# A change to a kernel

A Trainium2 kernel in raw Bass. Each change is traced through the code before it is run; then its result is given, and at the end why.

## The inputs

From the reference program:

~~~python
D_MODEL = 2048
BATCH = 1
SEQ = 256
DEPTH = 1
SSM_GROUP = 16
SSM_WIDTH = D_MODEL // 2
SSM_GROUPS = SSM_WIDTH // SSM_GROUP
SSM_STATE = 64
DT_MIN = 0.001
DT_MAX = 0.1
N_HEADS = 16
QK_NOPE = 128
QK_ROPE = 64
V_HEAD = 128
Q_LORA = 512
KV_LORA = 512
ROPE_THETA = 10000.0
BLOCK_Q = 128
N_BRANCHES = 2
GATE_WIDTH = N_BRANCHES * D_MODEL
IN_WIDTH = SSM_WIDTH + Q_LORA + KV_LORA + QK_ROPE + GATE_WIDTH
D_FF = -(-8 * D_MODEL // (3 * 256)) * 256
DEEPNORM_ALPHA = (2.0 * DEPTH) ** 0.25
DEEPNORM_BETA = (8.0 * DEPTH) ** -0.25
LN_EPS = 1e-5
RMS_EPS = 1e-6
kernel_name = "hybrid_s5_mla_gated_deepnorm"
~~~

The reference program's inputs, by name, type and shape:

~~~text
x: float32 [1, 256, 2048]
positions: int32 [1, 256]
w_in: float32 [1, 2048, 6208]
ssm_lambda_re: float32 [1, 64, 64]
ssm_lambda_im: float32 [1, 64, 64]
ssm_log_dt: float32 [1, 64]
ssm_b_re: float32 [1, 64, 64, 16]
ssm_b_im: float32 [1, 64, 64, 16]
ssm_c_re: float32 [1, 64, 16, 64]
ssm_c_im: float32 [1, 64, 16, 64]
ssm_d: float32 [1, 64, 16]
w_glu: float32 [1, 1024, 4096]
q_norm_g: float32 [1, 512]
w_uq: float32 [1, 512, 3072]
kv_norm_g: float32 [1, 512]
w_ukv: float32 [1, 512, 4096]
w_out: float32 [1, 2048, 2048]
ln1_g: float32 [1, 2048]
ln1_b: float32 [1, 2048]
w_ffn_gate: float32 [1, 2048, 5632]
w_ffn_up: float32 [1, 2048, 5632]
w_ffn_down: float32 [1, 5632, 2048]
ln2_g: float32 [1, 2048]
ln2_b: float32 [1, 2048]
~~~

## The kernel

This version passes the check below. Parts that the changes do not touch are left out, as marked.

~~~python
from contextlib import ExitStack
import numpy as np
import concourse.bass as bass
from concourse import mybir
P = 128
TOK = 256
D = 2048
SSM_W, LORA, ROPE, HEADS = 1024, 512, 64, 16
GROUP, STATE = 16, 64
D_FF = 5632
ALPHA = 2.0 ** 0.25
LN_EPS, RMS_EPS = 1e-5, 1e-6
SM_SCALE = 1.0 / (192.0 ** 0.5)
KT = D // P
FT = D_FF // P
UT = SSM_W // P
CT = LORA // P
SLAB = 8 * P
RING = 4
# ... lines 20 to 22 left out
NC = TOK // STEP
# ... lines 24 to 33 left out
FFN_PER, FFN_TURNS = 8, FT // 2
DOWN0 = FFN0 + FFN_PER * FFN_TURNS
DOWN_PER = 22
# ... lines 37 to 42 left out
C_ID, C_MASK, C_T, C_ONES, C_INVF, C_HALFPI, C_RMSEPS, C_LNEPS = 0, 128, 384, 640, 768, 769, 770, 771
# ... lines 44 to 56 left out
POOL_HEAD = (10, 13, 16, 19)
DVE_HEAD = tuple(k for k in range(HEAD_PER) if k != HEAD_HOLE and k not in POOL_HEAD)
N_DVE, N_POOL = len(DVE_HEAD), len(POOL_HEAD)
LO_HEAD = HEAD0
# ... lines 61 to 67 left out
class Steps:
    def __init__(self, eng, sem):
        self.eng, self.sem, self.base, self.n = eng, sem, 0, 0
    def __call__(self, ins):
        ins.then_inc(self.sem, 1)
        self.n += 1
    def wait(self):
        self.eng.wait_ge(self.sem, self.base + self.n)
# ... lines 76 to 81 left out
def build(nc, slabs, x, pos, consts, cols, ssm, ssm_b, ssm_c, ln_rows, out):
    with ExitStack() as ctx:
        def sem(name):
            return ctx.enter_context(nc.semaphore(name))
        base = 16512
        def at(name, off, shape, dt=F32):
            return nc.alloc_sbuf_tensor_at(name, shape, dt, offset=off)
        o = base
        raw = at("raw", o, [P, RING, SLAB]); o += RING * SLAB * 4
        whi = at("whi", o, [P, RING, SLAB], F32R); o += RING * SLAB * 4
# ... lines 92 to 98 stand in the diff
        start = at("start", o, [P, 8]); o += 32
        a0 = o
        xT = at("xT", a0, [P, KT, 2, TOK], F32R)
        rows = at("rows", a0, [P, 2, D])
        gb = at("gb", a0 + 16384, [P, 2, D])
        a1 = a0 + 32768
        cT = at("cT", a1, [P, 2 * CT, 2, TOK], F32R)
        prod = at("prod", a1 + 16384, [P, 4, PT * NC])
        wpad = at("wpad", a1 + 16384, [P, 2, PT, P])
        cosT = at("cosT", a1 + 24576, [P, PT, NC])
        sinT = at("sinT", a1 + 26624, [P, PT, NC])
        states = at("states", a1 + 28672, [P, 2, PT * NC])
        wtmpC = at("wtmpC", a1 + 24576, [P, 4, (STEP - 1) * PT * GROUP])
        mixT = at("mixT", a1, [P, KT, 2, TOK], F32R)
        hT = at("hT", a1, [P, KT, 2, TOK], F32R)
        a2 = a1 + 32768
        kmat = at("kmat", a2, [P, PT, P])
        tmp = at("tmp", a2, [P, 4, TOK])
        a3 = a2 + 4096
        act = at("act", a3, [P, FT, 2, TOK], F32R)
        o = a3
        mla = at("mla", o, [P, KT, TOK])
        xrow = at("xrow", o, [P, 2, D]); o += 16384
# ... lines 122 to 135 left out
        cP = at("cP", o, [P, PAIRS, 2, GROUP]); o += 4096
        prob = at("prob", o, [P, 384]); o += 1536
        probT = at("probT", o, [P, 384]); o += 1536
        ropecs = at("ropecs", o, [P, 2, TOK]); o += 2048
        sp = at("ssm_small", o, [P, 12, PAIRS]); o += 1536
        power = at("power", o, [P, 2, 5, PAIRS]); o += 1280
        d4 = at("d4", o, [P, 4, UT]); o += 128
# ... lines 143 to 148 stand in the diff
        ang = at("ang", a2 + 1024, [P, 3, TOK])
        squares = at("squares", a1 + 24576, [P, 8, TOK])
        rinv = at("rinv", a2, [P, 2, TOK])
# ... lines 152 to 158 stand in the diff
        hi_ready, lo_dve, lo_pool, slab_used = sem("hi_ready"), sem("lo_dve"), sem("lo_pool"), sem("slab_used")
        half_done, row_free = sem("half_done"), sem("row_free")
        tile_free = [sem(f"tile_free{b}") for b in range(2)]
        rope_read, glu_a_read = sem("rope_read"), sem("glu_a_read")
        in_x = [sem(f"in_x{n}") for n in range(4)]
        in_ident, in_cst, in_ssm, in_small, in_rows, in_gb = sem("in_ident"), sem("in_cst"), sem("in_ssm"), sem("in_small"), sem("in_rows"), sem("in_gb")
        out_stored = sem("out_stored")
        dve_step, act_step = sem("dve_step"), sem("act_step")
        xt_psum, xt_hi, xt_lo = sem("xt_psum"), sem("xt_hi"), sem("xt_lo")
        ssm_exp, ssm_phase, ssm_trig = sem("ssm_exp"), sem("ssm_phase"), sem("ssm_trig")
        rope_phase, rope_trig = sem("rope_phase"), sem("rope_trig")
        sq_ready, ss_psum, rms_root, c_ready, c_hi, c_lo = (sem(n) for n in (
            "sq_ready", "ss_psum", "rms_root", "c_ready", "c_hi", "c_lo"))
        phase_ready, trig_ready, bu_psum, rotated, states_ready = (
            sem(n) for n in ("phase_ready", "trig_ready", "bu_psum", "rotated", "states_ready"))
        pad_zero, u_zero, c_zero, k_zero, in_u, in_d, in_y = (sem(n) for n in (
            "pad_zero", "u_zero", "c_zero", "k_zero", "in_u", "in_d", "in_y"))
        b_base, c_base, b_powers, c_powers, wt_psum, wb_ready, k_psum, k_ready, y_psum, y_ready = (sem(n) for n in (
            "b_base", "c_base", "b_powers", "c_powers", "wt_psum", "wb_ready", "k_psum", "k_ready", "y_psum", "y_ready"))
        qk_ready, scores, max_ready, exp_done, prob_ready, pt_psum, pt_copied = (
            sem(n) for n in ("qk_ready", "scores", "max_ready", "exp_done", "prob_ready",
                             "pt_psum", "pt_copied"))
        o_psum, o_read, v_ready = sem("o_psum"), sem("o_read"), sem("v_ready")
        y_act, y_hi, y_lo = sem("y_act"), sem("y_hi"), sem("y_lo")
        glu_tanh, mix_sum, mix_hi, mix_lo = (sem(n) for n in (
            "glu_tanh", "mix_sum", "mix_hi", "mix_lo"))
        var_ready, root_ready, normed, h_psum, h_dve, h_act, h_hi, h_lo, h_rows = (sem(n) for n in (
# ... lines 186 to 193 stand in the diff
        @block.sync
        def _(sy):
            def load(at_dram, s, done, count):
                sy.wait_ge(done, count)
                sy.dma_start(raw[:, s:s + 1, :], slabs[bass.ds(at_dram, 1)].rearrange("a p n -> p a n")
                             ).then_inc(raw_ready[s], 16)
            def skip(s, done, count):
                sy.wait_ge(done, count)
                sy.sem_inc(raw_ready[s], 16)
# ... lines 203 to 205 left out
            def load_x(n):
                cut = slice(n * 512, (n + 1) * 512)
                sy.dma_start(xrow[:, :, cut], x_v[:, :, cut]).then_inc(in_x[n], 16)
            def first_slab(s):
                sy.dma_start(raw[:, s:s + 1, :], slabs[s:s + 1].rearrange("a p n -> p a n")
                             ).then_inc(raw_ready[s], 16)
            sy.dma_start(cst[:, 0:P], consts[:, 0:P]).then_inc(in_ident, 16)
# ... lines 213 to 218 left out
            sy.dma_start(sp[:, 0:3, :], ssm).then_inc(in_ssm, 16)
            sy.dma_start(cst[:, P:C_N], consts[:, P:C_N]).then_inc(in_cst, 16)
# ... lines 221 to 224 left out
            sy.dma_start(bpar[:], ssm_b).then_inc(in_small, 16)
            load(6, 2, lo_dve, 3)
            sy.dma_start(cP[:], ssm_c).then_inc(in_small, 16)
            sy.dma_start(col[:], cols).then_inc(in_small, 16)
            sy.dma_start(posi[:], pos.to_broadcast([P, TOK])).then_inc(in_small, 16)
            for b in range(STEP):
                for q in range(4):
                    sy.dma_start(d4[32 * b:32 * b + 32, q, :], cols[32 * q:32 * q + 32, P_D:P_D + UT]).then_inc(in_d, 16)
# ... lines 233 to 242 left out
            def shift(b):
                return 1 if b < STEP - 1 else 0
            def pieces(n):
                return [(p // 4, p % 4) for p in range(3 * n, 3 * n + 3 if n < 4 else 16)]
            def spread_u(n):
                if n == 0:
                    sy.wait_ge(u_zero, 2)
                    for e in range(2):
                        sy.wait_ge(tile_free[e], FREE0[e])
# ... lines 252 to 255 left out
            def gather_y(m0, m1, n):
                if n == 0:
                    sy.wait_ge(bu_psum, HG)
                    sy.wait_ge(y_ready, m1 + 1)
                for b, q in pieces(n):
                    j = (b + 1) % STEP
                    sy.dma_start(yb[32 * q:32 * q + 32, m0:m1, j, :],
                                 u4[32 * b:32 * b + 32, 4 * m0 + q:4 * m1:4, shift(b):shift(b) + NC]).then_inc(in_y, 16)
            def head_loads(i, spread=False, gather=False):
                for k in range(HEAD_PER):
                    before = k - RING - (RING if k - RING == HEAD_HOLE else 0)
                    if before < 0:
                        done, count = lo_dve, i * N_DVE + (LO_HEAD + before + 1)
                    elif before in POOL_HEAD:
                        done, count = lo_pool, i * N_POOL + (POOL_HEAD.index(before) + 1)
                    else:
                        done, count = lo_dve, i * N_DVE + (LO_HEAD + DVE_HEAD.index(before) + 1)
# ... lines 273 to 284 left out
            def rows_in(i):
                sy.wait_ge(slab_used, GLU0)
# ... lines 287 to 294 left out
            with sy.Fori(2, 4) as i:
# ... lines 296 to 298 left out
            with sy.Fori(0, 4) as i:
                for k in range(4):
                    load(i * 4 + (D_GLU0 + 16) + k, k, *late(i * 4 + (GLU0 + 16) + k))
                sy.dma_start(gb[:, :, bass.ds(i * 512, 512)],
                             ln_rows[0:1, :, bass.ds(i * 512, 512)].to_broadcast([P, 2, 512])).then_inc(in_gb, 16)
            with sy.Fori(0, 8) as i:
# ... lines 305 to 310 left out
            with sy.Fori(1, FFN_TURNS) as i:
                for k in range(FFN_PER):
                    load(i * FFN_PER + (D_FFN0 + k), k % RING, *late(i * FFN_PER + (FFN0 + k)))
            sy.wait_ge(h_rows, 16)
            sy.dma_start(gb[:], ln_rows[1:2].rearrange("a b n -> a (b n)").to_broadcast([P, 2 * D])
                         .rearrange("p (b n) -> p b n", b=2)).then_inc(in_gb, 16)
            with sy.Fori(0, DOWN_PER) as i:
                for k in range(4):
                    load(i * 4 + D_DOWN0 + k, k, *late(i * 4 + (DOWN0 + k)))
# ... lines 320 to 336 stand in the diff
                               ).then_inc(done, 1 + empty_after)
        @block.gpsimd
        def _(po):
            for c in (0, NC):
                nc.gpsimd.memset(u4[:, :, c:c + 1], 0.0).then_inc(u_zero, 1)
            nc.gpsimd.memset(ca[:], 0.0).then_inc(c_zero, 1)
            nc.gpsimd.memset(wpad[:], 0.0).then_inc(pad_zero, 1)
            for i in range(HG):
                if i:
                    po.wait_ge(y_psum, i)
# ... lines 347 to 359 stand in the diff
            def high(i, start, per, k, hole=(), empty=0):
                if k % per in hole:
                    return
                s = (start + k) % RING
                v = i * per + (start + k)
                if isinstance(i, int) and i == 0 and start + k < RING:
                    ac.wait_ge(raw_ready[s], 16)
                else:
                    ac.wait_ge(raw_ready[s], i * (16 * per // RING) + 16 * ((start + k) // RING + 1))
                    ac.wait_ge(slab_used, v - (RING - 1))
                while (k + 1 + empty) % per in hole:
                    empty += 1
                nc.scalar.activation(whi[:, s, :], raw[:, s, :], ACT.Copy).then_inc(hi_ready, 1 + empty)
            for k in range(8):
                ac.wait_ge(xt_psum, k + 1)
                nc.scalar.activation(xT[:, 2 * k:2 * k + 2, 0, :],
                                     ps[:, 2 + k % 6, :].rearrange("p (a t) -> p a t", a=2), ACT.Copy).then_inc(xt_hi, 1)
                if k == 3:
                    high(0, 0, FRONT_PER, 0)
            for k in (1, 2, 3):
                high(0, 0, FRONT_PER, k)
# ... lines 381 to 383 left out
            def front_copy(i, e, slot):
                ac.wait_ge(slab_used, i * 4 + 2 * e + 2)
                nc.scalar.activation(zT[:, bass.ds(slot, 1), :], ps[:, e:e + 1, 0:TOK], ACT.Copy).then_inc(tile_free[e], 1)
            def u_copy(m):
                e = (m + 1) % 2
                ac.wait_ge(slab_used, 2 * m + 20)
                nc.scalar.activation(ustage[:, m, :, :].rearrange("p j k -> p k j"),
                                     ps[:, e, 0:TOK].rearrange("p (k j) -> p k j", j=STEP), ACT.Copy).then_inc(tile_free[e], 1)
# ... lines 392 to 398 left out
            nc.scalar.activation(sp[:, 5, :], theta[:, 0:PAIRS], ACT.Sin, scale=TWO_PI).then_inc(ssm_trig, 1)
            st(nc.scalar.activation(sp[:, 6, :], theta[:, 0:PAIRS], ACT.Abs))
            st.wait()
            nc.scalar.activation(sp[:, 6, :], sp[:, 6, :], ACT.Sin, scale=-TWO_PI,
                                 bias=cst[:, C_HALFPI:C_HALFPI + 1]).then_inc(ssm_trig, 1)
# ... lines 404 to 414 left out
            nc.scalar.activation(ropecs[:, 0, :], ropecs[:, 0, :], ACT.Sin, scale=-1.0,
                                 bias=cst[:, C_HALFPI:C_HALFPI + 1]).then_inc(rope_trig, 1)
# ... lines 417 to 428 left out
            for n in range(2):
                ac.wait_ge(ss_psum, n + 1)
                nc.scalar.activation(rinv[:, n, :], ps[:, SC + n, 0:TOK], ACT.Sqrt, scale=1.0 / LORA,
                                     bias=cst[:, C_RMSEPS:C_RMSEPS + 1]).then_inc(rms_root, 1)
# ... lines 433 to 435 left out
            for m in range(8):
                ac.wait_ge(c_ready, m + 1)
                nc.scalar.activation(cT[:, m, 0, :], zT[:, m, :], ACT.Copy).then_inc(c_hi, 1)
# ... lines 439 to 451 left out
            def trig(n, part):
                if part == 0:
                    ac.wait_ge(phase_ready, n + 1)
                    nc.scalar.activation(sinT[:], cosT[:], ACT.Sin, scale=TWO_PI).then_inc(trig_ready, 1)
# ... lines 456 to 459 left out
                nc.scalar.activation(cosT[:], cosT[:], ACT.Sin, scale=-TWO_PI,
                                     bias=cst[:, C_HALFPI:C_HALFPI + 1]).then_inc(trig_ready, 1)
# ... lines 462 to 464 left out
            def y_high(m):
                ac.wait_ge(y_act, 1 if m < UT - 2 else 2)
                ac.wait_ge(y_psum, HG)
                nc.scalar.activation(yT[:, m, 0, :].rearrange("p (k j) -> p j k", j=STEP), yb[:, m], ACT.Copy).then_inc(y_hi, 1)
            def head_turn(i, last=False):
                def hp(k):
                    high(i, HEAD0, HEAD_PER, k, (HEAD_HOLE,))
                def latent(k, to, h):
                    if h % 2 == 0:
                        ac.wait_ge(half_done, i * 6 + (k + h // 2 + 1))
                    else:
                        ac.wait_ge(slab_used, i * HEAD_PER + (HEAD0 + k + h // 2 + 1))
                    nc.scalar.activation(to[:, h, :], ps[:, h % 2, 0:TOK], ACT.Copy).then_inc(tile_free[h % 2], 1)
# ... lines 478 to 492 left out
                def base():
                    ac.wait_ge(pad_zero, i + 1)
                    for g in range(2):
                        half = slice(64 * g, 64 * g + 64)
# ... lines 497 to 499 left out
                    for g in range(2):
                        half = slice(64 * g, 64 * g + 64)
# ... lines 502 to 519 left out
                def values_out():
                    for t in range(2):
                        if t == 0:
                            ac.wait_ge(half_done, i * 6 + 6)
                        else:
                            ac.wait_ge(slab_used, i * HEAD_PER + HEAD0 + 8)
                        nc.scalar.activation(vT[:, t, :], ps[:, TP + t, :], ACT.Copy).then_inc(v_ready, 1)
# ... lines 527 to 571 left out
            def gate_tanh(i, e):
                ac.wait_ge(slab_used, i * GLU_PER + (GLU0 + 2 * e + 2))
                nc.scalar.activation(tmpB[:, e, :], ps[:, 2 * e + 1, 0:TOK], ACT.Tanh, scale=0.5).then_inc(glu_tanh, 1)
            def mix_high(kt, e):
                ac.wait_ge(mix_sum, kt + 1)
                nc.scalar.activation(mixT[:, bass.ds(kt, 1), 0, :], tmpB[:, 4 + e:5 + e, :], ACT.Copy, scale=0.5).then_inc(mix_hi, 1)
# ... lines 578 to 591 left out
            def norm_root(t, count):
                ac.wait_ge(var_ready, count)
                nc.scalar.activation(rstd[:, t:t + 1], moments[:, t, 1:2], ACT.Sqrt, bias=cst[:, C_LNEPS:C_LNEPS + 1]
                                     ).then_inc(root_ready, 1)
# ... lines 596 to 607 left out
            def scale(k):
# ... lines 609 to 611 left out
                nc.scalar.activation(tmp[:, k % 4, :], ps[:, 2 + (k // 2) % 6, (k % 2) * TOK:(k % 2 + 1) * TOK], ACT.Identity,
                                     bias=col[:, P_B1 + k:P_B1 + k + 1], scale=col[:, P_G1 + k:P_G1 + k + 1]
                                     ).then_inc(h_act, 1)
            for k in range(KT):
                if k % 4 < 2:
                    scale(k + 2)
# ... lines 618 to 620 left out
                nc.scalar.activation(hT[:, k, 0, :], tmp[:, k % 4, :], ACT.Copy).then_inc(h_hi, 1)
                if k in (11, 13):
                    high(0, FFN0, FFN_PER, RING + (k - 11) // 2)
            def ffn_turn(i, first):
                for e in range(2):
                    if not (first and e == 0):
                        high(i, FFN0, FFN_PER, 4 * e + RING)
                        high(i, FFN0, FFN_PER, 4 * e + 1 + RING)
                    ac.wait_ge(row_free, i * 4 + 11 + 2 * e)
                    nc.scalar.activation(tmp[:, 1, :], tmp[:, 0, :], ACT.Silu).then_inc(ffn_silu, 1)
                    high(i, FFN0, FFN_PER, 4 * e + 2 + RING)
                    high(i, FFN0, FFN_PER, 4 * e + 3 + RING)
                    ac.wait_ge(ffn_prod, i * 2 + e + 1)
                    nc.scalar.activation(act[:, bass.ds(i * 2 + e, 1), 0, :], tmp[:, 3:4, :], ACT.Copy).then_inc(act_hi, 1)
# ... lines 635 to 650 stand in the diff
            def head_low(i, k):
                if k in POOL_HEAD:
                    pe.wait_ge(lo_pool, i * N_POOL + (POOL_HEAD.index(k) + 1))
                else:
                    pe.wait_ge(lo_dve, i * N_DVE + (LO_HEAD + DVE_HEAD.index(k) + 1))
            def late_low(v):
                pe.wait_ge(lo_dve, v + (LO_GLU - GLU0 + 1))
            def row_bank(m):
                pe.wait_ge(row_free, m + 1)
            def fold_tile(bank, s, b, src, kts, first, last):
                for n, kt in enumerate(kts):
                    hi = whi[:, s, (b + n) * P:(b + n + 1) * P]
                    lo = wlo[:, s, (b + n) * P:(b + n + 1) * P]
                    mm(ps[:, bank, 0:TOK], hi, src[:, kt, 0, :], start=(first and n == 0), stop=False)
                    mm(ps[:, bank, 0:TOK], hi, src[:, kt, 1, :], start=False, stop=False)
                    ins = mm(ps[:, bank, 0:TOK], lo, src[:, kt, 0, :], start=False,
                             stop=(last and n == len(kts) - 1))
                return ins
            def feature_tile(bank, s, b, src, kts, first, last):
                for n, kt in enumerate(kts):
                    hi = whi[:, s, (b + n) * P:(b + n + 1) * P]
                    lo = wlo[:, s, (b + n) * P:(b + n + 1) * P]
                    mm(ps[:, bank, :], hi, src[:, kt].rearrange("p a t -> p (a t)"),
                       start=(first and n == 0), stop=False)
# ... lines 675 to 687 stand in the diff
                pe.wait_ge(in_x[k // 2], 16)
                if k >= 6:
                    pe.wait_ge(xt_lo, k - 5)
                for a in range(2):
                    for t in range(2):
                        kt = 2 * k + a
                        ins = nc.tensor.transpose(ps[:, 2 + k % 6, a * TOK + t * P:a * TOK + (t + 1) * P],
                                                  xrow[:, t, kt * P:(kt + 1) * P], ident)
                ins.then_inc(xt_psum, 1)
            def front_half(i, e, h, empty_after=0):
                pe.wait_ge(lo_dve, i * 4 + (2 * e + h + 1))
                fold_tile(e, 2 * e + h, 0, xT, range(8 * h, 8 * h + 8), h == 0, h == 1
                          ).then_inc(slab_used, 1 + empty_after)
# ... lines 701 to 725 left out
            with pe.Fori(0, HG) as i:
# ... lines 727 to 729 left out
                def latent_tiles(k, n0, n_tiles, src0, extra=0):
                    head_low(i, k)
                    for b in range(n_tiles):
                        evicted(b % 2, n0 + b // 2)
                        ins = fold_tile(b % 2, k % RING, CT * b, cT, range(src0, src0 + CT), True, True)
                        if b < n_tiles - 1:
                            ins.then_inc(half_done, 1)
                    ins.then_inc(slab_used, 1 + extra)
# ... lines 738 to 766 left out
                def y_product():
                    pe.wait_ge(k_ready, i * 10 + 10)
                    pe.wait_ge(states_ready, i * 2 + 2)
                    for n in range(PT):
                        o_ = ps[:, YP, n * NC:(n + 1) * NC]
# ... lines 772 to 776 left out
                def score(h):
# ... lines 778 to 783 left out
                    for q, (c0, n) in enumerate(((0, P), (P, 2 * P))):
                        o_ = ps[:, SC, c0:c0 + n]
# ... lines 786 to 788 left out
                def turn_probs(h):
# ... lines 790 to 794 left out
                    nc.tensor.transpose(ps[:, TP, 2 * P:3 * P], prob[:, 2 * P:3 * P], ident).then_inc(pt_psum, 1)
# ... lines 796 to 803 left out
                def gate_half(n):
# ... lines 805 to 811 left out
                    ins.then_inc(slab_used, 1)
# ... lines 813 to 821 left out
                for h in range(2):
                    head_low(i, 6 + h)
                    for t in range(2):
                        ins = row_tile(TP + t, (6 + h) % RING, t, cT, range(CT + 2 * h, CT + 2 * h + 2), h == 0, h == 1)
                        if h == 1 and t == 0:
                            ins.then_inc(half_done, 1)
                    ins.then_inc(slab_used, 1)
# ... lines 829 to 841 left out
            for half in (0, 1):
                for e in range(2):
# ... lines 844 to 849 left out
                    if half == 1:
                        ins.then_inc(slab_used, 1)
            def glu_tile(i, e):
                late_low(i * GLU_PER + (GLU0 + e))
                fold_tile(e, e, 0, yT, range(UT), True, True).then_inc(slab_used, 1)
# ... lines 855 to 861 left out
            def panel(src, src_ready, n_slabs, slot0, v, low, m):
                def part(k, t):
                    if t == 0:
                        pe.wait_ge(src_ready, 2 * k + 2)
                        low(v + k)
                    if k == 0:
                        row_bank(m + t)
                    ins = row_tile(t, (slot0 + k) % RING, t, src, (2 * k, 2 * k + 1), k == 0, k == n_slabs - 1)
                    if t == 0 and k == n_slabs - 1:
                        ins.then_inc(half_done, 1)
                    if t == 1:
                        ins.then_inc(slab_used, 1)
                for k in range(n_slabs - RING):
                    part(k, 0)
                    part(k, 1)
                for t in range(2):
                    for k in range(n_slabs - RING, n_slabs):
                        part(k, t)
# ... lines 880 to 897 left out
            for k in range(KT):
                h, n = k // 8, k % 8
                if k == 0:
                    for e in range(2):
                        row_bank(8 + e)
                pe.wait_ge(h_lo, k + 1)
                for e in range(2):
                    if n == 0:
                        late_low(FFN0 + 2 * h + e)
                    ins = feature_tile(e, 2 * h + e, n, hT, (k,), k == 0, k == KT - 1)
                    if n == 7:
                        ins.then_inc(slab_used, 1)
            def ffn_tiles(i, e0):
                for e in range(e0, 4):
                    row_bank(i * 4 + (8 + e))
                    for h in range(2):
                        k = 2 * e + h
                        late_low(i * FFN_PER + (FFN0 + k))
                        feature_tile(e % 2, k % RING, 0, hT, range(8 * h, 8 * h + 8), h == 0, h == 1
                                     ).then_inc(slab_used, 1)
# ... lines 918 to 927 stand in the diff
            V = nc.vector
            def front_low(v):
                low_part(ve, V, v, v % RING, lo_dve, FRONT_HOLES if v == HEAD0 - FRONT_HOLES - 1 else 0)
            for k in range(8):
                ve.wait_ge(xt_hi, k + 1)
                V.tensor_tensor(xT[:, 2 * k:2 * k + 2, 1, :], ps[:, 2 + k % 6, :].rearrange("p (a t) -> p a t", a=2),
                                xT[:, 2 * k:2 * k + 2, 0, :].bitcast(F32), ALU.subtract).then_inc(xt_lo, 1)
# ... lines 935 to 940 left out
            def s5_angle():
# ... lines 942 to 945 left out
                st(V.tensor_scalar(w[1], w[0], MAGIC, None, ALU.add)); st.wait()
                st(V.tensor_scalar(w[1], w[1], MAGIC, None, ALU.subtract)); st.wait()
                V.tensor_tensor(theta[:, 0:PAIRS], w[0], w[1], ALU.subtract).then_inc(ssm_phase, 1)
                st(V.tensor_tensor(w[2], re, re, ALU.mult))
                st(V.tensor_tensor(w[3], im, im, ALU.mult)); st.wait()
                st(V.tensor_tensor(w[2], w[2], w[3], ALU.add)); st.wait()
# ... lines 952 to 967 left out
            def s5_powers():
# ... lines 969 to 988 left out
                st(V.tensor_scalar(t[0], theta[:], MAGIC, None, ALU.add)); st.wait()
                st(V.tensor_scalar(t[0], t[0], MAGIC, None, ALU.subtract)); st.wait()
# ... lines 991 to 1006 left out
            def rope_angle():
                st(V.tensor_copy(ang[:, 0, :], posi[:])); st.wait()
                st(V.tensor_scalar(ang[:, 0, :], ang[:, 0, :], cst[:, C_INVF:C_INVF + 1], None, ALU.mult)); st.wait()
                st(V.tensor_scalar(ang[:, 1, :], ang[:, 0, :], INV_2PI, MAGIC, ALU.mult, ALU.add)); st.wait()
                st(V.tensor_scalar(ang[:, 1, :], ang[:, 1, :], MAGIC, None, ALU.subtract)); st.wait()
                for part in (PI_A, PI_B, PI_C):
                    st(V.scalar_tensor_tensor(ang[:, 0, :], ang[:, 1, :], -part, ang[:, 0, :], ALU.mult, ALU.add)); st.wait()
# ... lines 1014 to 1022 left out
            ve.wait_ge(slab_used, 18)
# ... lines 1024 to 1061 left out
            with ve.Fori(0, HG) as i:
# ... lines 1063 to 1076 left out
                def sums(to, from_, ops, signal):
                    st.wait()
                    for g in range(2):
                        half = slice(64 * g, 64 * g + 64)
# ... lines 1081 to 1119 left out
                def recur(n0, n1):
                    if n0 == 0:
                        st.wait()
                    for n in range(n0, n1):
                        a_ = sp[:, 3, bass.ds(i * PT + n, 1)].to_broadcast([P, NC])
                        part = slice(n * NC, (n + 1) * NC)
# ... lines 1126 to 1137 left out
                def y_out():
                    ve.wait_ge(y_psum, i + 1)
                    parts = ((slice(0, P - 32), 1), (slice(P - 32, P), 0))
# ... lines 1141 to 1181 left out
                def head_out(h):
# ... lines 1183 to 1185 left out
                    V.scalar_tensor_tensor(g_, g_, 1.0, ps[:, OP, 0:TOK], ALU.add, ALU.mult).then_inc(o_read, 1)
# ... lines 1187 to 1231 left out
            for m in range(UT):
                ve.wait_ge(y_hi, m + 1)
                V.tensor_tensor(yT[:, m, 1, :].rearrange("p (k j) -> p j k", j=STEP), yb[:, m],
                                yT[:, m, 0, :].rearrange("p (k j) -> p j k", j=STEP).bitcast(F32), ALU.subtract).then_inc(y_lo, 1)
            def mix(kt, e):
# ... lines 1237 to 1240 left out
                st(V.scalar_tensor_tensor(tmpB[:, 3:4, :], gate[:, bass.ds(kt, 1), :], 1.0, tmpB[:, 2:3, :],
                                          ALU.add, ALU.mult)); st.wait()
                V.scalar_tensor_tensor(tmpB[:, 4 + e:5 + e, :], tmpB[:, 3:4, :], 0.5, mla[:, bass.ds(kt, 1), :],
                                       ALU.mult, ALU.add).then_inc(mix_sum, 1)
# ... lines 1245 to 1249 left out
            def late_low(v, s):
                low_part(ve, V, v, s, lo_dve)
            def glu_turn(i, first):
# ... lines 1253 to 1257 left out
                if not first:
# ... lines 1259 to 1267 left out
            with ve.Fori(1, 8) as i:
# ... lines 1269 to 1272 left out
            late_low(OUT0 + 2, 2)
            mix_low(KT - 1, 1)
            late_low(OUT0 + 3, 3)
            def residual(n, t, m, half, v_last):
                if t == 0:
                    ve.wait_ge(half_done, half + 1)
                else:
                    ve.wait_ge(slab_used, v_last + 1)
                r_ = rows[:, t, bass.ds(n * 512, 512)]
# ... lines 1282 to 1290 stand in the diff
            ve.wait_ge(in_rows, 64)
            def out_low(i, k):
                late_low(i * OUT_PER + (OUT0 + RING + k), k % RING)
            def out_residual(i, t):
                residual(i, t, i * 2, i + 6 * HG, i * OUT_PER + OUT0 + OUT_PER - 1)
            with ve.Fori(0, 3) as i:
                st.enter(i, DVE_OUT_STEPS)
# ... lines 1298 to 1308 left out
            def normalise_rows(t):
                for c in range(4):
                    r_ = rows[:, t, c * 512:(c + 1) * 512]
                    V.tensor_scalar(r_, r_, moments[:, t, 0:1], rstd[:, t:t + 1], ALU.subtract, ALU.mult
# ... lines 1313 to 1319 left out
            def scale(k):
# ... lines 1321 to 1326 left out
            def h_low(k):
                ve.wait_ge(h_hi, k + 1)
                V.tensor_tensor(hT[:, k, 1, :], tmp[:, k % 4, :], hT[:, k, 0, :].bitcast(F32), ALU.subtract).then_inc(h_lo, 1)
# ... lines 1330 to 1339 left out
            def ffn_turn(i, first):
                def tile_sum(out_, bank, v):
                    ve.wait_ge(slab_used, v + 1)
                    V.tensor_reduce(out_, ps[:, bank, :].rearrange("p (a t) -> p t a", a=2), mybir.AxisListType.X, ALU.add
                                    ).then_inc(row_free, 1)
                for e in range(2):
# ... lines 1346 to 1357 left out
                    ve.wait_ge(row_free, i * 4 + (12 + 2 * e))
# ... lines 1359 to 1361 left out
                    V.tensor_tensor(act[:, bass.ds(n, 1), 1, :], tmp[:, 3:4, :],
                                    act[:, bass.ds(n, 1), 0, :].bitcast(F32), ALU.subtract).then_inc(act_lo, 1)
                    ve.wait_ge(act_lo, n + 1)
            def h_row(c):
                cut = bass.ds(c * 256, 256)
                r_ = rows[:, :, cut]
                V.tensor_tensor(r_, r_, gb[:, 0:1, cut].to_broadcast([P, 2, 256]), ALU.mult).then_inc(h_rows, 1)
                ve.wait_ge(h_rows, c * 2 + 1)
                V.tensor_tensor(r_, r_, gb[:, 1:2, cut].to_broadcast([P, 2, 256]), ALU.add).then_inc(h_rows, 1)
            ffn_turn(0, True)
            ve.wait_ge(in_gb, 64)
            ve.wait_ge(h_psum, 8)
            with ve.Fori(1, 9) as i:
                h_row(i - 1)
                ffn_turn(i, False)
            with ve.Fori(9, FFN_TURNS) as i:
                ffn_turn(i, False)
            ve.wait_ge(h_rows, 16)
            def down_low(n, k):
# ... lines 1381 to 1408 stand in the diff
    if k >= SLAB:
        return t.reshape(m // P, P, k // SLAB, SLAB).transpose(0, 2, 1, 3).reshape(-1, P, SLAB)
    n = SLAB // k
    return t.reshape(m // P // n, n, P, k).transpose(0, 2, 1, 3).reshape(-1, P, SLAB)
def blocks_for_rows(w):
    return w.reshape(-1, 2, P, 512).transpose(0, 2, 1, 3).reshape(-1, P, SLAB)
def pack_slabs(w_in, w_uq, w_ukv, w_glu, w_out, w_gate, w_up, w_down):
# ... lines 1416 to 1418 left out
    o_gm = o_gs + D
    half = ROPE // 2
    k_rope = w_in[:, o_kr:o_gs]
    parts = [blocks_for_features(np.concatenate([w_in[:, o_q:o_kr], k_rope, k_rope, w_in[:, :SSM_W]], axis=1))]
    uq = w_uq.reshape(LORA, HEADS, P + ROPE)
    ukv = w_ukv.reshape(LORA, HEADS, 2 * P)
    for g in range(HG):
        hs = slice(4 * g, 4 * g + 4)
        parts.append(blocks_for_features(uq[:, hs, :P].reshape(LORA, 512)))
        parts.append(blocks_for_features(ukv[:, hs, :P].reshape(LORA, 512)))
        parts.append(blocks_for_features(np.concatenate([uq[:, hs, P:P + half].reshape(LORA, P),
                                                         uq[:, hs, P + half:].reshape(LORA, P)], axis=1)))
        parts.append(blocks_for_rows(ukv[:, hs, P:].reshape(LORA, 512)))
        parts.append(blocks_for_features(w_in[:, o_gm + 512 * g:o_gm + 512 * (g + 1)]))
        parts.append(blocks_for_features(w_in[:, o_gs + 512 * g:o_gs + 512 * (g + 1)]))
# ... lines 1434 to 1442 left out
    return np.concatenate(parts, axis=0)
# ... lines 1444 to 1487 left out
~~~

## The check

Each version is built for the chip and then run in the instruction-level simulator with its race detector on. The run must end, and the outputs must be finite and agree with the reference within bounds. A version can fail by a data race, a semaphore race, a deadlock, NaN or inf, wrong values, a read of memory that it has not written, or a refusal by the build. The simulator fills memory that was never written with NaN and refuses most reads of bytes that still belong to an earlier tile.

## Change 1, to the kernel above

~~~diff
--- before.py
+++ after.py
@@ -92,7 +92,7 @@
         wlo = at("wlo", o, [P, RING, SLAB], F32R); o += RING * SLAB * 4
         cst = at("cst", o, [P, C_N]); o += 3104
         col = at("col", o, [P, P_N]); o += 192
-        stats = at("stats", o, [P, 2, 4, 6]); o += 192
+        stats = at("stats", o, [P, 2, 5, 6]); o += 256
         moments = at("moments", o, [P, 2, 2]); o += 32
         rstd = at("rstd", o, [P, 2]); o += 32
         sm = at("sm", o, [P, 8]); o += 32
@@ -143,6 +143,10 @@
         vT = at("vT", o, [P, 2, 4 * P]); o += 4096
         qr = at("qr", o, [P, 2, TOK]); o += 2048
         assert o <= a3 + FT * 2 * TOK * 4 and a3 + FT * 2 * TOK * 4 + 4 * PAIRS <= nc.sbuf_usable_end
+        lnrow = at("lnrow", a1, [P, D], F32R)
+        scol = at("scol", a2, [P, 2, P], F32R)
+        srow = at("srow", a2 + 1024, [P, 2, P], F32R)
+        rdiag = at("rdiag", a2 + 2048, [P, 2, P])
         bpar = at("bpar", a1, [P, 2, PAIRS, GROUP])
         bprod = at("bprod", a1 + 4096, [P, 4, PAIRS * GROUP])
         posi = at("posi", a2, [P, TOK], I32)
@@ -152,7 +156,6 @@
         theta = at("theta", a3 + FT * 2 * TOK * 4, [P, PAIRS])
         ps = ctx.enter_context(nc.psum_tensor("ps", [P, 8, 512], F32))
         GEMM, BU, YP, SC, TP, OP = 0, 2, 4, 5, 6, 7
-        OUT_CUT = ((0, 512, 1024), (0, 768, 1536))
         ident = cst[:, C_ID:C_ID + P]
         tvals = cst[:, C_T:C_T + TOK]
         raw_ready = [sem(f"raw_ready{s}") for s in range(RING)]
@@ -186,8 +189,8 @@
             "var_ready", "root_ready", "normed", "h_psum", "h_dve", "h_act", "h_hi", "h_lo", "h_rows"))
         ffn_silu, ffn_prod, act_hi, act_lo, out_ready = (sem(n) for n in (
             "ffn_silu", "ffn_prod", "act_hi", "act_lo", "out_ready"))
-        shift_ready, out_normed, out_scaled, out_ready_pool = (sem(n) for n in (
-            "shift_ready", "out_normed", "out_scaled", "out_ready_pool"))
+        lnrow_hi, lnrow_lo, split_done, s_ready, s_psum, s_copied, diag_ready, x_psum, out_act = (sem(n) for n in (
+            "lnrow_hi", "lnrow_lo", "split_done", "s_ready", "s_psum", "s_copied", "diag_ready", "x_psum", "out_act"))
         def blocks(a):
             return a[:].rearrange("p c n (b g x) -> p c n b g x", b=STEP, g=2)
         block = ctx.enter_context(nc.Block())
@@ -320,17 +323,21 @@
             out_v = out.rearrange("(t p) d -> p t d", p=P)
             def store(t, c0, c1):
                 sy.dma_start(out_v[:, t, c0:c1], rows[:, t, c0:c1]).then_inc(out_stored, 16)
-            for t, (c0, c1, c2) in enumerate(OUT_CUT):
-                sy.wait_ge(out_ready, 2 * t + 1)
-                store(t, c0, c1)
-                if t == 0:
-                    sy.wait_ge(out_ready, 2)
-                    store(0, c1, c2)
-                sy.wait_ge(out_ready_pool, t + 1)
-                store(t, c2, D)
-            sy.wait_ge(out_ready, 4)
-            store(1, c1, c2)
-            sy.wait_ge(out_stored, 6 * 16)
+            sy.wait_ge(out_ready, 1)
+            store(0, 0, 512)
+            for n in (1, 2):
+                sy.wait_ge(out_act, n)
+                store(0, n * 512, n * 512 + 512)
+            sy.wait_ge(out_ready, 2)
+            store(0, 1536, D)
+            for n in (1, 2):
+                sy.wait_ge(out_ready, 2 + n)
+                store(1, n * 512, n * 512 + 512)
+            sy.wait_ge(out_act, 3)
+            store(1, 0, 512)
+            sy.wait_ge(out_ready, 5)
+            store(1, 1536, D)
+            sy.wait_ge(out_stored, 8 * 16)
         def low_part(eng, unit, v, s, done, empty_after=0):
             eng.wait_ge(hi_ready, v + 1)
             unit.tensor_tensor(wlo[:, s, :], raw[:, s, :], whi[:, s, :].bitcast(F32), ALU.subtract
@@ -347,13 +354,6 @@
                     nc.gpsimd.memset(wpad[:], 0.0).then_inc(pad_zero, 1)
                 for k in POOL_HEAD:
                     low_part(po, nc.gpsimd, i * HEAD_PER + HEAD0 + k, k % RING, lo_pool)
-            po.wait_ge(in_gb, 80)
-            for t in range(2):
-                c2 = OUT_CUT[t][2]
-                po.wait_ge(out_normed, t + 1)
-                nc.gpsimd.tensor_tensor(rows[:, t, c2:], rows[:, t, c2:], gb[:, 0, c2:], ALU.mult).then_inc(out_scaled, 1)
-                po.wait_ge(out_scaled, t + 1)
-                nc.gpsimd.tensor_tensor(rows[:, t, c2:], rows[:, t, c2:], gb[:, 1, c2:], ALU.add).then_inc(out_ready_pool, 1)
         @block.scalar
         def _(ac):
             st = Steps(ac, act_step)
@@ -635,16 +635,29 @@
             ffn_turn(0, True)
             with ac.Fori(1, FFN_TURNS) as i:
                 ffn_turn(i, False)
-            with ac.Fori(0, DOWN_PER - 1) as i:
+            ac.wait_ge(in_gb, 80)
+            for k in range(4):
+                high(0, DOWN0, 4, k + RING)
+                half, cut = slice(64 * (k // 2), 64 * (k // 2) + 64), slice(1024 * (k % 2), 1024 * (k % 2) + 1024)
+                ac.wait_ge(slab_used, DOWN0)
+                nc.scalar.activation(lnrow[half, cut], gb[half, k // 2, cut], ACT.Copy).then_inc(lnrow_hi, 1)
+            with ac.Fori(1, DOWN_PER - 1) as i:
                 for k in range(4):
                     high(i, DOWN0, 4, k + RING)
             first_root()
-            for t in range(2):
-                norm_root(t, 3 + t)
-                ac.wait_ge(shift_ready, t + 1)
-                c2 = OUT_CUT[t][2]
-                nc.scalar.activation(rows[:, t, c2:], rows[:, t, c2:], ACT.Identity, bias=sm[:, t:t + 1],
-                                     scale=rstd[:, t:t + 1]).then_inc(out_normed, 1)
+            def s_copy(t, bank):
+                ac.wait_ge(s_psum, t + 1)
+                nc.scalar.activation(srow[:, t, :], ps[:, bank, 0:P], ACT.Copy).then_inc(s_copied, 1)
+            def out_copy(t, n, bank, count):
+                ac.wait_ge(x_psum, count)
+                nc.scalar.activation(rows[:, t, n * 512:n * 512 + 512], ps[:, bank, :], ACT.Copy).then_inc(out_act, 1)
+            norm_root(0, 3)
+            s_copy(0, 7)
+            norm_root(1, 4)
+            out_copy(0, 1, 2, 1)
+            out_copy(0, 2, 3, 2)
+            s_copy(1, 0)
+            out_copy(1, 0, 4, 6)
         @block.tensor
         def _(pe):
             mm = nc.tensor.matmul
@@ -675,13 +688,14 @@
                     done = last and n == len(kts) - 1
                     ins = mm(ps[:, bank, TOK:512], lo, src[:, kt, 0, :], start=False, stop=done)
                 return ins
-            def row_tile(bank, s, t, src, kts, first, last):
+            def row_tile(bank, s, t, src, kts, first, last, c0=0, c1=512):
                 for n, kt in enumerate(kts):
-                    hi, lo = whi[:, s, n * 512:(n + 1) * 512], wlo[:, s, n * 512:(n + 1) * 512]
+                    hi, lo = whi[:, s, n * 512 + c0:n * 512 + c1], wlo[:, s, n * 512 + c0:n * 512 + c1]
                     xh, xl = src[:, kt, 0, t * P:(t + 1) * P], src[:, kt, 1, t * P:(t + 1) * P]
-                    mm(ps[:, bank, :], xh, hi, start=(first and n == 0), stop=False)
-                    mm(ps[:, bank, :], xh, lo, start=False, stop=False)
-                    ins = mm(ps[:, bank, :], xl, hi, start=False, stop=(last and n == len(kts) - 1))
+                    o_ = ps[:, bank, 0:c1 - c0]
+                    mm(o_, xh, hi, start=(first and n == 0), stop=False)
+                    mm(o_, xh, lo, start=False, stop=False)
+                    ins = mm(o_, xl, hi, start=False, stop=(last and n == len(kts) - 1))
                 return ins
             pe.wait_ge(in_ident, 16)
             for k in range(8):
@@ -918,10 +932,57 @@
             ffn_tiles(0, 2)
             with pe.Fori(1, FFN_TURNS) as i:
                 ffn_tiles(i, 0)
-            with pe.Fori(0, 2) as i:
+            with pe.Fori(0, 1) as i:
                 for p in range(2):
                     panel(act, act_lo, DOWN_PER, DOWN_PER * p, i * (2 * DOWN_PER) + DOWN0 + DOWN_PER * p, late_low,
                           i * 4 + (8 + 2 * FT + 2 * p))
+            panel(act, act_lo, DOWN_PER, 2 * DOWN_PER, DOWN0 + 2 * DOWN_PER, late_low, 8 + 2 * FT + 4)
+            v, m = DOWN0 + 3 * DOWN_PER, 8 + 2 * FT + 6
+            def last_part(k, t):
+                def part(bank, c0, c1):
+                    return row_tile(bank, (v + k) % RING, t, act, (2 * k, 2 * k + 1), k == 0, k == DOWN_PER - 1, c0, c1)
+                if t == 0:
+                    part(0, 0, 512)
+                else:
+                    part(1, 0, 256)
+                    part(6, 256, 512).then_inc(slab_used, 1)
+            for k in range(DOWN_PER - RING):
+                late_low(v + k)
+                for t in range(2):
+                    if k == 0:
+                        row_bank(m + t)
+                    last_part(k, t)
+            for k in range(DOWN_PER - RING, DOWN_PER):
+                late_low(v + k)
+                ins = row_tile(0, (v + k) % RING, 0, act, (2 * k, 2 * k + 1), False, k == DOWN_PER - 1)
+            ins.then_inc(half_done, 1)
+            for k in range(DOWN_PER - RING, DOWN_PER):
+                ins = row_tile(1, (v + k) % RING, 1, act, (2 * k, 2 * k + 1), False, k == DOWN_PER - 1, 0, 256)
+            ins.then_inc(split_done, 1)
+            def turn_shift(t, bank):
+                pe.wait_ge(s_ready, t + 1)
+                nc.tensor.transpose(ps[:, bank, 0:P], scol[:, t, :].bitcast(F32), ident).then_inc(s_psum, 1)
+            for k in range(DOWN_PER - RING, DOWN_PER):
+                row_tile(6, (v + k) % RING, 1, act, (2 * k, 2 * k + 1), False, k == DOWN_PER - 1, 256, 512).then_inc(slab_used, 1)
+                if k == DOWN_PER - 2:
+                    turn_shift(0, 7)
+            def offset(t, n, bank, scaled):
+                pe.wait_ge(s_copied, t + 1)
+                cut = slice(n * 512, n * 512 + 512)
+                ins = mm(ps[:, bank, :], srow[:, t, :], lnrow[:, cut], start=True, stop=not scaled)
+                if scaled:
+                    pe.wait_ge(diag_ready, t + 1)
+                    ins = mm(ps[:, bank, :], rdiag[:, t, :], rows[:, t, cut], start=False, stop=True)
+                ins.then_inc(x_psum, 1)
+            pe.wait_ge(lnrow_lo, 4)
+            offset(0, 1, 2, True)
+            offset(0, 2, 3, True)
+            pe.wait_ge(row_free, 2 + 8 + 2 * FT + 7)
+            turn_shift(1, 0)
+            offset(1, 1, 5, False)
+            offset(1, 2, 7, False)
+            offset(1, 3, 0, False)
+            offset(1, 0, 4, True)
         @block.vector
         def _(ve):
             st = Steps(ve, dve_step)
@@ -1282,9 +1343,9 @@
                 V.scalar_tensor_tensor(r_, r_, ALPHA, ps[:, t, :], ALU.mult, ALU.add).then_inc(row_free, 1)
                 ve.wait_ge(row_free, m + (t + 3))
                 st(V.bn_stats(stats[:, t, bass.ds(n, 1), :].rearrange("p a b -> p (a b)"), r_))
-            def statistics(t):
+            def statistics(t, parts=4):
                 st.wait()
-                V.bn_aggr(moments[:, t, :], stats[:, t, :, :].rearrange("p a b -> p (a b)")).then_inc(var_ready, 1)
+                V.bn_aggr(moments[:, t, :], stats[:, t, 0:parts, :].rearrange("p a b -> p (a b)")).then_inc(var_ready, 1)
             def inverse_root(t, count):
                 ve.wait_ge(root_ready, count)
                 st(V.reciprocal(rstd[:, t:t + 1], rstd[:, t:t + 1])); st.wait()
@@ -1381,28 +1442,72 @@
                 late_low(DOWN0 + n * DOWN_PER + k, (n * DOWN_PER + k) % RING)
             def down_residual(n, t):
                 residual(n, t, n * 2 + (8 + 2 * FT), n + 6 * HG + 4, n * DOWN_PER + DOWN0 + DOWN_PER - 1)
+            def times_gain(n, t):
+                st.wait()
+                r_ = rows[:, t, n * 512:n * 512 + 512]
+                st(V.tensor_tensor(r_, r_, gb[:, 0, n * 512:n * 512 + 512], ALU.mult))
+            def lnrow_low(k):
+                half, cut = slice(64 * (k // 2) + 32, 64 * (k // 2) + 64), slice(1024 * (k % 2), 1024 * (k % 2) + 1024)
+                ve.wait_ge(lnrow_hi, k + 1)
+                V.tensor_tensor(lnrow[half, cut], gb[half, k // 2, cut], lnrow[half, cut].bitcast(F32), ALU.subtract
+                                ).then_inc(lnrow_lo, 1)
             for n in range(4):
                 for k in range(RING, DOWN_PER):
                     down_low(n, k)
+                    if n == 0 and k in (10, 12, 14, 16):
+                        lnrow_low(k // 2 - 5)
+                    if n == 0 and k == 18:
+                        st(V.memset(scol[:].bitcast(F32), 0.0)); st.wait()
+                        st(V.memset(scol[:, :, 64:P:32].bitcast(F32), 1.0))
                 if n < 3:
                     down_residual(n, 0)
                     down_low(n + 1, 0)
                     down_low(n + 1, 1)
+                    if n > 0:
+                        times_gain(n, 0)
                     down_residual(n, 1)
                     down_low(n + 1, 2)
                     down_low(n + 1, 3)
-            for t in range(2):
-                down_residual(3, t)
-                statistics(t)
-                inverse_root(t, 3 + t)
-                if t == 0:
-                    ve.wait_ge(in_gb, 80)
-                V.scalar_tensor_tensor(sm[:, t:t + 1], moments[:, t, 0:1], -1.0, rstd[:, t:t + 1], ALU.mult, ALU.mult
-                                       ).then_inc(shift_ready, 1)
-                for c0, c1 in zip(OUT_CUT[t], OUT_CUT[t][1:]):
-                    r_ = rows[:, t, c0:c1]
-                    st(V.scalar_tensor_tensor(r_, r_, moments[:, t, 0:1], gb[:, 0, c0:c1], ALU.subtract, ALU.mult)); st.wait()
-                    V.scalar_tensor_tensor(r_, r_, rstd[:, t:t + 1], gb[:, 1, c0:c1], ALU.mult, ALU.add).then_inc(out_ready, 1)
+                    times_gain(n, 1)
+            def shift(t):
+                st(V.scalar_tensor_tensor(sm[:, t:t + 1], moments[:, t, 0:1], -1.0, rstd[:, t:t + 1], ALU.mult, ALU.mult)); st.wait()
+                st(V.tensor_copy(scol[:, t, 0:64:32], sm[:, t:t + 1].to_broadcast([P, 2]))); st.wait()
+                V.tensor_tensor(scol[:, t, 1:2], sm[:, t:t + 1], scol[:, t, 0:1].bitcast(F32), ALU.subtract).then_inc(s_ready, 1)
+                V.tensor_scalar(rdiag[:, t, :], ident, rstd[:, t:t + 1], None, ALU.mult).then_inc(diag_ready, 1)
+            def centred(t, n):
+                r_ = rows[:, t, n * 512:n * 512 + 512]
+                st(V.scalar_tensor_tensor(r_, r_, moments[:, t, 0:1], gb[:, 0, n * 512:n * 512 + 512], ALU.subtract, ALU.mult))
+            def scaled(t, n):
+                st.wait()
+                r_ = rows[:, t, n * 512:n * 512 + 512]
+                V.scalar_tensor_tensor(r_, r_, rstd[:, t:t + 1], gb[:, 1, n * 512:n * 512 + 512], ALU.mult, ALU.add).then_inc(out_ready, 1)
+            def half_residual(e):
+                if e == 0:
+                    ve.wait_ge(split_done, 1)
+                else:
+                    ve.wait_ge(slab_used, DOWN0 + 4 * DOWN_PER)
+                r_ = rows[:, 1, 1536 + 256 * e:1792 + 256 * e]
+                st(V.scalar_tensor_tensor(r_, r_, ALPHA, ps[:, (1, 6)[e], 0:TOK], ALU.mult, ALU.add)); st.wait()
+                st(V.bn_stats(stats[:, 1, 3 + e, :], r_))
+            down_residual(3, 0)
+            statistics(0)
+            inverse_root(0, 3)
+            shift(0)
+            centred(0, 0)
+            scaled(0, 0)
+            half_residual(0)
+            half_residual(1)
+            statistics(1, 5)
+            centred(0, 3)
+            inverse_root(1, 4)
+            shift(1)
+            scaled(0, 3)
+            times_gain(3, 1)
+            st.wait()
+            for n, bank, count in ((1, 5, 3), (2, 7, 4), (3, 0, 5)):
+                r_ = rows[:, 1, n * 512:n * 512 + 512]
+                ve.wait_ge(x_psum, count)
+                V.scalar_tensor_tensor(r_, r_, rstd[:, 1:2], ps[:, bank, :], ALU.mult, ALU.add).then_inc(out_ready, 1)
 def blocks_for_features(w):
     k, m = w.shape
     t = w.reshape(k // P, P, m // P, P).transpose(2, 1, 0, 3).reshape(m // P, P, k)
~~~

### Trace

1. The diff in order.
 - `stats` grows to [P,2,5,6], `o += 256`.
 - New SBUF names: `lnrow` at a1 (8192 B), and `scol`, `srow`, `rdiag` at a2, a2+1024, a2+2048.
 - `OUT_CUT` goes. Four semaphores go and nine arrive.
 - Sync: eight stores on `out_ready` and `out_act`.
 - GpSimd: the output tail is removed.
 - ScalarE: the first DOWN trip is peeled, with four `lnrow` copies. New tail: `s_copy`, `out_copy`.
 - TensorE: `row_tile` takes columns. The last panel is split over banks 0, 1, 6, then `turn_shift` and `offset` use banks 7, 2, 3, 0, 5, 4.
 - VectorE: `statistics` takes `parts`; `times_gain`, `lnrow_low`, `scol` memsets and a new tail are added.

2. Space. 16512 + 3·16384 = 65664; cst 68768; col 68960; stats 69216; moments, rstd, sm and start give a0 = 69344. a1 = 102112, a2 = 134880, a3 = 138976. FT·2·TOK·4 = 90112 gives 229088, and theta (PAIRS = 32, from cP's 4096 B) ends at 229216. The Trainium skill (SBUF) puts active size at 224 KiB = 229376, so 160 B remain. The value of `sbuf_usable_end` is not printed. Offsets stay multiples of 32.

3. Does `lnrow` overwrite live `hT`? ScalarE runs `ac.wait_ge(slab_used, DOWN0)` first, so every FFN slab, hence every hT matmul, has finished. Its gb read follows `wait_ge(in_gb, 80)`: 4·16 + 16 = 80.

4. Peeled trip: `high(0, DOWN0, 4, k+4)` waits slab_used DOWN0+k+1, as trip 0 did. The loop 1..20 ends at slab 80+7 = 87 of 88. VectorE's `lnrow_low` runs at k = 10, 12, 14, 16 with index 0..3 and waits lnrow_hi 1..4. hi for slab 10 is issued after all four copies, so no cycle forms.

5. Contents of `lnrow`: k=0,1 fill partitions 0–63 with gain, k=2,3 fill 64–127 with bias. The low parts overwrite 32–63 and 96–127, inputs and output in one quadrant. VectorE lost its own `in_gb` wait. Does it read gb early? `ve.wait_ge(lnrow_hi, k+1)` precedes each new gb read, and ScalarE had waited for 80. Ordered.

6. `scol`: memset zero, `st.wait()`, then ones at columns 64 and 96. It covers tmp[0], last read by the Silu whose `ffn_silu` feeds the product, and the act_lo wait ends the FFN turn. `shift` writes s_hi at 0 and 32, s_lo at 1. Transposed against lnrow this gives s_hi·g_hi + s_lo·g_hi + s_hi·g_lo + b_hi + b_lo, which is s·g + b. `srow` covers tmp[1], consumed long before s_psum; `rdiag` covers tmp[2]. F32R operands `srow` and `lnrow` are written through F32R names; `rdiag` and `rows` are both F32.

7. Panels. `Fori(0, 1)` does panels 0 and 1; then the third has slot 44 (mod 4 = 0), m = 8+2FT+4. Last: m = 8+2FT+6, and `row_bank(m+t)` waits 2FT+15+t, exactly residual(2,t)'s increment. slab_used: 18 increments from bank-6 parts for k<18, four more at k = 18..21: 22. hi of slab 21 needs DOWN0+84, the count after k = 17, so the deferred pass holds all four slabs. `start` is true only at k=0, `stop` only at 21. The Trainium skill (PSUM) has first_mm clear one bank; the three groups are in separate banks.

8. Is there a deadlock in the tail? PE issues half_done and split_done, then at k=20 waits s_ready 1. VectorE reaches it through residual(3,0) (half_done), var_ready 3, ScalarE root_ready 3 and shift(0). None needs bank 6. PE then completes slab_used DOWN0+88; VectorE's half_residual(1), statistics and var_ready 4 follow. ScalarE's s_copy(0,7) needs only PE's transpose before norm_root(1,4). No cycle.

9. PSUM banks. Bank 0: the transpose follows row_free 2+8+2FT+7 = 2FT+17; residual(3,0) waits m+t+3 = 14+2FT+3, the same count. offset(1,3,0) follows s_copied 2, after ScalarE's read. Bank 7: s_copied 2 also covers its first read. VectorE reads banks 1 and 6 after split_done and the final slab_used. Banks 2, 3, 4 go to ScalarE on x_psum 1, 2, 6; banks 5, 7, 0 to VectorE on 3, 4, 5, matching issue order. The Trainium skill (TensorE) states that matmuls complete in program order, so the counts identify their banks.

10. Rows. Does `offset(1,0,4,True)` use ungained rows? `times_gain(n, 1)` sits outside `if n > 0`, so t=1 has n = 0, 1, 2 gained, and n=3 by the explicit call. t=0 has n = 1, 2 gained; n = 0 and 3 go through centred/scaled. Each is gained once. bn_stats is finished by the `st.wait()` inside times_gain, and shift's waits cover the gain before diag_ready.

11. Stats. t=0 aggregates 4 entries; t=1 aggregates three of 512 and two of 256 columns, cuts 1536:1792 and 1792:2048. Does bn_aggr weight unequal counts? The Trainium skill does not say; six values per entry leave room for counts. All five entries are written and st-waited.

12. Stores: out_ready 1 = (0,0), 2 = (0,3), 3..5 = (1,1..3); out_act 1, 2, 3 = (0,1), (0,2), (1,0). Each store matches, and 8·16 is waited. Same-engine centred-to-scaled chains all have `st.wait()`.

13. Forecast: no failure found. The riskiest access is PE's reuse of bank 0 for the second transpose, closed by `pe.wait_ge(row_free, 2 + 8 + 2 * FT + 7)`. The remaining doubts are the uneven bn_aggr and 160 B of space.

Verdict before the run: it passes the check (chance of passing: 82 in 100).

### Result

The version passed the check. It also gave the right result on a Trainium2 chip.

## Why change 1 passed

A near version read memory that it had not written, or went out of bounds:

~~~text
RuntimeError: Attempt to read data for sbuf tensor scol_100 (id: 57) accessed memory that's potentially conflicting with
  - scol_r_101 (line 88, 
~~~

From that version to this one:

~~~diff
--- before.py
+++ after.py
@@ -145,5 +145,5 @@
         assert o <= a3 + FT * 2 * TOK * 4 and a3 + FT * 2 * TOK * 4 + 4 * PAIRS <= nc.sbuf_usable_end
         lnrow = at("lnrow", a1, [P, D], F32R)
-        scol, scol_r = at("scol", a2, [P, 2, P]), at("scol_r", a2, [P, 2, P], F32R)
+        scol = at("scol", a2, [P, 2, P], F32R)
         srow = at("srow", a2 + 1024, [P, 2, P], F32R)
         rdiag = at("rdiag", a2 + 2048, [P, 2, P])
@@ -962,5 +962,5 @@
             def turn_shift(t, bank):
                 pe.wait_ge(s_ready, t + 1)
-                nc.tensor.transpose(ps[:, bank, 0:P], scol[:, t, :], ident).then_inc(s_psum, 1)
+                nc.tensor.transpose(ps[:, bank, 0:P], scol[:, t, :].bitcast(F32), ident).then_inc(s_psum, 1)
             for k in range(DOWN_PER - RING, DOWN_PER):
                 row_tile(6, (v + k) % RING, 1, act, (2 * k, 2 * k + 1), False, k == DOWN_PER - 1, 256, 512).then_inc(slab_used, 1)
@@ -1458,6 +1458,6 @@
                         lnrow_low(k // 2 - 5)
                     if n == 0 and k == 18:
-                        st(V.memset(scol[:], 0.0)); st.wait()
-                        st(V.memset(scol[:, :, 64:P:32], 1.0))
+                        st(V.memset(scol[:].bitcast(F32), 0.0)); st.wait()
+                        st(V.memset(scol[:, :, 64:P:32].bitcast(F32), 1.0))
                 if n < 3:
                     down_residual(n, 0)
@@ -1472,6 +1472,6 @@
             def shift(t):
                 st(V.scalar_tensor_tensor(sm[:, t:t + 1], moments[:, t, 0:1], -1.0, rstd[:, t:t + 1], ALU.mult, ALU.mult)); st.wait()
-                st(V.tensor_copy(scol_r[:, t, 0:64:32], sm[:, t:t + 1].to_broadcast([P, 2]))); st.wait()
-                V.tensor_tensor(scol_r[:, t, 1:2], sm[:, t:t + 1], scol[:, t, 0:1], ALU.subtract).then_inc(s_ready, 1)
+                st(V.tensor_copy(scol[:, t, 0:64:32], sm[:, t:t + 1].to_broadcast([P, 2]))); st.wait()
+                V.tensor_tensor(scol[:, t, 1:2], sm[:, t:t + 1], scol[:, t, 0:1].bitcast(F32), ALU.subtract).then_inc(s_ready, 1)
                 V.tensor_scalar(rdiag[:, t, :], ident, rstd[:, t:t + 1], None, ALU.mult).then_inc(diag_ready, 1)
             def centred(t, n):
~~~

The place most easily broken is `scol`. It is zeroed and given ones by VectorE, filled by `shift`, read back for the low part, and turned by TensorE. `shift` writes its high and low parts as F32R, while the memset, the read-back in the subtraction and the transpose take F32. `scol` itself is no matmul operand: the products read `srow`.

The near version covered this with two allocations at `a2`, `scol` in F32 and `scol_r` in F32R. It wrote `scol_r[:, t, 0:64:32]` and then read `scol[:, t, 0:1]`. The simulator keeps ownership of bytes by tensor name, so most reads through `scol` of bytes last written as `scol_r` are refused. The message names exactly that pair. The failing read is likely the subtraction in `shift`, the first read of `scol` in program order.

This version allocates only `scol = at("scol", a2, [P, 2, P], F32R)` and changes the type with `.bitcast(F32)` on the same tensor, so every byte read was written under the name it is read by. The deciding rule comes from the message and from the check's statement on an earlier tile's bytes.

The order is kept too: `st.wait()` stands between the copy and the subtraction, and `then_inc(s_ready, 1)` meets `pe.wait_ge(s_ready, t + 1)`. PSUM bank 0 is free for the second transpose after `pe.wait_ge(row_free, 2 + 8 + 2 * FT + 7)`. The chip run also gave the right result.

The trace in hindsight. The forecast was right. Steps 6 to 10 decided it: contents of `scol`, slab counts, bank reuse and gain applied once per block. The recount agrees: 160 bytes left, `row_free` 2FT+17, `slab_used` DOWN0+88, `x_psum` 1 to 6. Step 6 named the writes of `scol` but, on names, checked only `srow`, `lnrow`, `rdiag` and `rows`; it never tested the bitcast reads of `scol`, which the near version got wrong. Its "last read by the Silu" rests on left-out lines. The result settles the doubts over the unprinted `sbuf_usable_end` and over `bn_aggr` with uneven counts, which step 11 left to a guess.

To carry over. When a change writes a buffer as F32R and reads it as F32, check that each read goes through the same tensor name as the last write of those bytes, with a bitcast, and not through a second allocation at the same offset.
